# A change to a kernel

A Trainium2 kernel in raw Bass. Each change is traced through the code before it is run; then its result is given, and at the end why.

## The inputs

From the reference program:

~~~python
D_MODEL = 1024
BATCH = 1
SEQ = 128
DEPTH = 2
DEC_BATCH = 1
DEC_SEQ = 512
PAST_LEN = 256
GRID_W = 64
HEAD_DIM = 64
MIX_W = D_MODEL
H_A = 6
A_W = H_A * HEAD_DIM
H_B = 6
KV_B = 2
B_W = H_B * HEAD_DIM
H_C = 4
DIFF_HD = 32
C_W = H_C * 2 * DIFF_HD
CONV_W = 3
CHUNK = 64
Q_BLOCK = 128
ROPE_THETA = 10000.0
D_FF = 2816
N_EXP = 8
TOP_K = 2
D_FF_E = 1408
N_DENSE = (DEPTH + 1) // 2
N_MOE = DEPTH // 2
EPS = 1e-6
SPLIT_SIZES = (3 * A_W, A_W, 2 * H_A, 2 * H_A, B_W, KV_B * HEAD_DIM, KV_B * HEAD_DIM, C_W, C_W, C_W)
IN_COLS = 3 * A_W + A_W + 4 * H_A + B_W + 2 * KV_B * HEAD_DIM + 3 * C_W
kernel_name = 'hymba_deltanet_gqa_diff_dit_step'
~~~

The reference program's inputs, by name, type and shape:

~~~text
x_prompt: float32 [1, 128, 1024]
x_sample: float32 [1, 512, 1024]
state_delta: float32 [1, 2, 2, 6, 64, 64]
cache_gqa_k: float32 [1, 2, 256, 2, 64]
cache_gqa_v: float32 [1, 2, 256, 2, 64]
cache_diff_k: float32 [1, 2, 256, 4, 2, 32]
cache_diff_v: float32 [1, 2, 256, 4, 64]
c: float32 [1, 1024]
c_ctx: float32 [1024]
ada_w: float32 [2, 1024, 6144]
ada_b: float32 [2, 6144]
norm_mix: float32 [2, 1024]
norm_ffn: float32 [2, 1024]
w_in: float32 [2, 1024, 2968]
conv_w: float32 [2, 3, 1152]
dn_a_log: float32 [2, 2, 6]
dn_dt_bias: float32 [2, 2, 6]
dn_norm: float32 [2, 64]
gqa_q_norm: float32 [2, 64]
gqa_k_norm: float32 [2, 64]
diff_lambda: float32 [2, 4, 32]
diff_norm: float32 [2, 64]
w_out: float32 [2, 1024, 1024]
ffn_w_gu: float32 [1, 1024, 5632]
ffn_w_down: float32 [1, 2816, 1024]
moe_router: float32 [1, 1024, 8]
moe_w_gu: float32 [1, 8, 1024, 2816]
moe_w_down: float32 [1, 8, 1408, 1024]
final_norm: float32 [1024]
~~~

## The kernel

This version passes the check below. Parts that the changes do not touch are left out, as marked.

~~~python
import math
from contextlib import ExitStack, contextmanager
import numpy as np
import concourse.bass as bass
from concourse import mybir
F32 = mybir.dt.float32
I32 = mybir.dt.int32
U32 = mybir.dt.uint32
F32R = mybir.dt.float32r
ACT = mybir.ActivationFunctionType
ALU = mybir.AluOpType
AX = mybir.AxisListType
P = 128
D = 1024
KC = D // P
T = 640
NT = T // P
DEPTH = 2
HD = 64
HA = 6
# ... lines 21 to 33 left out
NE = 8
# ... lines 35 to 45 left out
class Chain:
    def __init__(self, eng, sem):
        self.eng, self.sem, self.n = eng, sem, 0
    def __call__(self, ins, wait=True):
        self.n += 1
        ins.then_inc(self.sem, 1)
        if wait:
            self.eng.wait_ge(self.sem, self.n)
@contextmanager
def stage(nc, names):
# ... lines 56 to 59 left out
    nc.clear_and_free_semaphores(list(sems.values()))
# ... lines 61 to 63 left out
def bcast_last(ap, n):
    return ap.unsqueeze(2).to_broadcast([ap.shape[0], ap.shape[1], n])
class Split:
    def __init__(self, k, scope, name, width, raw_slots, slots, tiles, sources, used=lambda n: ("w_used", n + 1),
# ... lines 68 to 78 left out
        count = [0] * raw_slots
# ... lines 80 to 100 left out
    def split_hi(self, act, s, n):
# ... lines 102 to 104 left out
        if n >= self.slots:
            sem, value = self.used(n - self.slots)
            act.wait_ge(s[sem], value)
        act.copy(self.hi[:, n % self.slots, 0:w], self.raw[:, q, 0:w]).then_inc(s["w_hi"], 1)
# ... lines 109 to 113 left out
class Kernel:
# ... lines 115 to 118 left out
        self.ps = ctx.enter_context(nc.psum_tensor("ps", [P, 8, 512], F32))
# ... lines 120 to 134 left out
    def prologue(self):
        nc, i, ps = self.nc, self.i, self.ps
# ... lines 137 to 140 left out
        with ExitStack() as scope:
# ... lines 142 to 146 left out
            modr = sb("mod_row", [P, 2, 512])
            cond = sb("cond_wide", [P, KC, 32])
# ... lines 149 to 153 left out
            with stage(nc, names) as (block, s):
# ... lines 155 to 181 left out
                def _(pool):
                    pool.memset(cond[:], 0.0).then_inc(s["cleared"], 1)
                @block.tensor
                def _(pe):
# ... lines 186 to 200 left out
                    pe.wait_ge(s["cond"], 1)
                    for q in range(NQ + 1):
                        if q < NQ:
                            if q >= 2:
                                pe.wait_ge(s["mod_row"], q - 1)
# ... lines 206 to 217 left out
                        if q:
                            pe.wait_ge(s["mod_row"], q)
# ... lines 220 to 226 left out
                def _(act):
                    act.wait_ge(s["cols_out"], 2)
                    act.wait_ge(s["cleared"], 1)
                    act.activation(cond[:, :, 0:2].rearrange("p k s -> p s k"),
                                   self.cols[:, 96:112].rearrange("p (s k) -> p s k", s=2),
                                   ACT.Silu).then_inc(s["cond"], 1)
# ... lines 233 to 237 left out
                    for q in range(NQ):
# ... lines 239 to 241 left out
                        act.copy(modr[:, q % 2, :], ps[:, q % 2, :]).then_inc(s["mod_row"], 1)
                @block.vector
                def _(dve):
# ... lines 245 to 260 left out
                    for q in range(NQ):
                        dve.wait_ge(s["mod_col"], q + 1)
                        dve.tensor_tensor(self.mod[:].rearrange("p l m k s -> p (l m k) s")[:, 16 * q:16 * q + 16, :]
# ... lines 264 to 266 left out
                                          .to_broadcast([P, 4, 4, 2]), ALU.add).then_inc(s["mod_sum"], 1)
# ... lines 268 to 275 left out
    def norm_programs(self, s, u, small, diag, mul, add, h=None, parts=None):
        ps, xT, sums = self.ps, self.xT, self.sums
# ... lines 278 to 280 left out
        def act_rest(act):
            for k in range(KC):
                act.wait_ge(s["scaled"], k + 1)
# ... lines 284 to 286 left out
                if parts:
                    act.wait_ge(s["moved"], 2 * k + 2)
                    act.copy(parts[0][:, k], u[:, k]).then_inc(s["n_hi"], 1)
# ... lines 290 to 292 left out
                dve.tensor_copy(small, sums[0]).then_inc(s["both"], 1)
                dve.wait_ge(s["both"], 1)
                dve.tensor_tensor(small, small, sums[1], ALU.add).then_inc(s["both"], 1)
# ... lines 296 to 303 left out
        def dve_rest(dve):
            dve.wait_ge(s["spread"], 1)
            halves = ps[:, 6:8, 0:T // 2]
            for k in range(KC + 1):
                if k < KC:
                    dve.tensor_tensor(u[:, k].rearrange("p (b n) -> p b n", b=2), xT[:, k].rearrange("p (b n) -> p b n", b=2), halves,
                                      ALU.mult).then_inc(s["scaled"], 1)
# ... lines 311 to 321 left out
        nc, i, ps = self.nc, self.i, self.ps
# ... lines 323 to 350 left out
    def in_proj(self, l, hhi, hlo):
        nc, i, ps, tm = self.nc, self.i, self.ps, self.tm
# ... lines 353 to 364 left out
        with ExitStack() as scope:
# ... lines 366 to 394 left out
            with stage(nc, names) as (block, s):
# ... lines 396 to 457 left out
                def _(pe):
# ... lines 459 to 471 left out
                    pe.wait_ge(s["scaled"], KC)
# ... lines 473 to 530 left out
                def _(act):
# ... lines 532 to 538 left out
                    for c in range(9):
# ... lines 540 to 543 left out
                        act.copy(pad[:, c + 1, at[1]:at[1] + T // 2 - P], ps[:, 2 * (c % 4), P:T // 2]).then_inc(s["fm_act"], 1)
                        if c:
                            silu(c - 1)
                    for q in range(20):
# ... lines 548 to 573 left out
                        if n < 3:
                            act.copy(tm[:, t, n * TMT:(n + 1) * TMT], ps[:, t, 0:TMT]).then_inc(s["tm_out"], 1)
# ... lines 576 to 585 left out
                def _(dve):
# ... lines 587 to 616 left out
                    qkv, bg, eg, glp = self.qkv, self.bg, self.eg, self.glp
# ... lines 618 to 667 left out
                    dve.tensor_tensor(eg[:, 1], eg[:, 1], bg[:, 0], ALU.mult).then_inc(s["half"], 1)
                    for j in range(2):
                        q = slice(64 * j, 64 * j + 64)
                        for a in range(2):
                            for half in range(2):
                                d = half ^ a
                                dve.tensor_copy(glp[q, a, :, 3 * d:3 * d + 3],
                                                eg[q, 2 + a, half].rearrange("p m (i j) -> p m i j", j=2)[:, :, :, j]
# ... lines 676 to 690 left out
    def delta_scan(self, l):
        nc, i, ps, qkv, bg = self.nc, self.i, self.ps, self.qkv, self.bg
        kqT, eg, glp, oA = self.kqT, self.eg, self.glp, self.oA
        W = HA * HD
        half_of = (slice(0, 64), slice(64, 128))
# ... lines 696 to 698 left out
        NU = len(units)
        SL = 3
        with ExitStack() as scope:
            def sb(name, shape, dt=F32):
                return scope.enter_context(nc.sbuf_tensor(f"{name}_{l}", shape, dt))
            MT = sb("MT", [P, NT, 2, HA, HD])
            AT = sb("AT", [P, NT, 2, HA, HD])
            XT = sb("XT", [P, 2, 2, HA, HD])
            F = sb("X_diag", [P, 2, 2, HA, HD])
            TF = sb("X_turned", [P, 2, HA, HD])
            Y = sb("Y", [P, 2, HA, HD])
            DT = sb("M_level", [P, 2, HA, HD])
            early = sb("G_decay", [P, 2 * D])
            G = early[:, 0:2 * W].rearrange("p (a h n) -> p a h n", a=2, h=HA)
# ... lines 713 to 719 stand in the diff
            z = sb("z", [P, 2, HA, HD])
            tq = self.rest[:, 1536:2304].rearrange("p (a h n) -> p a h n", a=2, h=HA)
            ob = sb("o_second", [P, NT, HA, HD])
            room = oA[:].rearrange("p t n -> p (t n)")
            tab = room[:, D:D + 512].rearrange("p (u n) -> p u n", u=2)
            cond = room[:, D + 512:D + 512 + 2 * KC + 32]
            prod = room[:, D + 560:D + 560 + 56 * 3]
            late = AT[:, 0:2].rearrange("p m a h n -> p (m a h n)")
            row = MT[:, 0].rearrange("p a h n -> p (a h n)")[:, 0:256]
            md, fd = self.diag_in, self.diag_out
            def ring(n):
                return early[:, n % SL * D:n % SL * D + D] if n % SL < 2 else room[:, 0:D] if n < 4 * KC else late[:, 0:D]
            def ox(q, t, a):
                return qkv[q, t, 0:HA, :] if a == 0 else ob[q, t]
            def tile(m, a, half):
                return m if a == half or m == 0 else NT - m
# ... lines 736 to 740 left out
            def pairs(ap):
                return ap.rearrange("p (i j) n -> p i j n", j=2)
            def v3(ap):
                return ap.rearrange("p (h d) -> p h d", d=HD)
            def head(ap, h, n=HD):
# ... lines 746 to 759 stand in the diff
                def _(sp):
                    sp.dma_start(tab[0:96], i["sub_tab"].rearrange("a n -> (a n)").partition_broadcast(96)).then_inc(s["tab_in"], 16)
                    for j in range(2):
                        sp.dma_start(S[64 * j:64 * j + 64, 1], i["state_delta"][0, l].rearrange(
                            "d (h j) k v -> j k d h v", j=2)[j]).then_inc(s["s_in"], 16)
                    def bring_out(n):
                        for a in range(2):
                            sp.wait_ge(s["turned"], 2 * n + a + 1)
                            sp.wait_ge(s["mt"], 2 * n + a + 1)
                            sp.dma_start(rows(md, n, a, 1, a), qkv[half_of[a], n, 0:HA, :]).then_inc(s["m_out"], 16)
                            sp.dma_start(rows(md, n, a, 1, 1 - a), MT[half_of[1 - a], n, a]).then_inc(s["m_out"], 16)
# ... lines 771 to 776 left out
                    def bring_blocks(p):
# ... lines 778 to 780 left out
                        for half in range(2):
                            sp.dma_start(F[half_of[half], p % 2].rearrange("p a h n -> p (a h) n"), rows(fd, p, 0, 2, half)
# ... lines 783 to 791 left out
                    for p in range(2, NT):
                        bring_blocks(p)
                        if p == 2:
                            sp.wait_ge(s["s_new"], 2)
                            for j in range(2):
                                sp.dma_start(self.o["state"][0, l].rearrange("d (h j) k v -> j k d h v", j=2)[j],
                                             S[64 * j:64 * j + 64, 0]).then_inc(s["s_out"], 16)
                    sp.wait_ge(s["s_out"], 32)
                @block.gpsimd
                def _(pool):
                    together = Chain(pool, s["o_pool"])
                    def log_decay(n, a):
                        if n:
                            pool.wait_ge(s["dec"], 2 * n + a - 1)
                        pool.tensor_tensor(G[:, a], bcast_mid(self.comp(K_U + a), HA), bcast_last(bg[:, 1, a, n, :], HD), ALU.mult
                                           ).then_inc(s["g"], 1)
                    def mask(n, a):
                        pool.wait_ge(s["at"], 2 * n + a + 1)
                        pool.tensor_tensor(AT[:, n, a], AT[:, n, a], bcast_mid(self.comp(K_U + a), HA), ALU.mult
                                           ).then_inc(s["atm"], 1)
                    def level(m, a, lev, sem):
                        pool.tensor_tensor(DT[:, a], MT[:, m, a], bcast_mid(self.comp(K_LV + 2 * lev + a), HA), ALU.mult
                                           ).then_inc(s[sem], 1)
                    def keys(sc, a):
                        if sc:
                            pool.wait_ge(s["upd"], 2 * (sc - 1) + a + 1)
                        for half, q in enumerate(half_of):
                            pool.tensor_tensor(kd[q, a], qkv[q, tile(sc, a, half), HA:2 * HA, :], bcast_last(eg[q, 1, a, sc, :], HD),
                                               ALU.mult).then_inc(s["kd"], 1)
                            pool.wait_ge(s["kd"], 4 * sc + 2 * a + half + 1)
                    def total(t, half):
                        d0, d1 = (ox(half_of[half], t, half), ox(half_of[half], NT - t, 1 - half))
                        together(pool.tensor_tensor(v3(oA[half_of[half], t, 0:AW]), d0, d1, ALU.add))
                    log_decay(0, 0)
                    log_decay(0, 1)
                    pool.memset(cond[:, 2 * KC:], 0.0).then_inc(s["cleared"], 1)
                    for n in range(NT):
                        if n + 1 < NT:
                            log_decay(n + 1, 0)
# ... lines 831 to 837 stand in the diff
                        pool.wait_ge(s["mt"], a + 1)
                        level(0, a, 0, "dt4")
                    keys(0, 0)
                    keys(0, 1)
                    for p in range(NT + 1):
                        sc = p - 1
                        lev, scan = p < NT, sc >= 0
# ... lines 845 to 848 left out
                        if scan and sc + 1 < NT:
# ... lines 850 to 854 left out
                        if scan and sc + 1 < NT:
                            keys(sc + 1, 1)
                        if sc == 3:
                            pool.wait_ge(s["ada_mm"], 4 * KC)
                            pool.wait_ge(s["sub"], 30)
                            pool.wait_ge(s["o_sum"], 8)
                            together(pool.tensor_tensor(v3(oA[:, 0, 0:AW]), ox(slice(0, P), 0, 0), ox(slice(0, P), 0, 1), ALU.add))
# ... lines 862 to 864 left out
                        if sc == 4:
                            pool.wait_ge(s["ada_mm"], NU * KC)
                            pool.wait_ge(s["o_sum"], 9)
# ... lines 868 to 870 left out
                def _(pe):
                    quads = ((0, 0), (1, 1), (0, 1), (1, 0))
                    def decay(n, a):
# ... lines 874 to 877 left out
                        for q in half_of:
                            mm = pe.matmul(decays[a][q], self.comp(K_SL + a)[q], flat(G[q, a]), start=True, stop=True)
                        mm.then_inc(s["dec"], 1)
                    def kk(n, a):
                        u = 2 * n + a
                        if u >= 2:
                            pe.wait_ge(s["at"], u - 1)
                        for i_ in range(3):
                            for j, half in quads:
                                q, t, at = half_of[j], tile(n, a, half), half_of[half]
# ... lines 888 to 911 stand in the diff
                        pe.wait_ge(s["xt"], 2 * u + 2)
                        for h in range(HA):
                            for q in half_of:
                                mm = pe.matmul(head(solved[q], h), XT[q, sc % 2, a, h], t1[q, a, h], start=True, stop=True)
                        mm.then_inc(s["xt1"], 1)
                    def grow(sc, a):
                        u = 2 * sc + a
                        pe.wait_ge(s["z"], u + 1)
                        pe.wait_ge(s["kd"], 2 * u + 2)
                        if u:
                            pe.wait_ge(s["s_new"], u)
                        for i_ in range(3):
                            for half, j in quads:
                                q, h = half_of[half], 2 * i_ + j
                                mm = pe.matmul(head(grown[half_of[j], half ^ a], i_), kd[q, a, h], z[q, a, h],
                                               start=True, stop=True)
                        mm.then_inc(s["upd"], 1)
                    def attend(sc, a):
                        u = 2 * sc + a
                        pe.wait_ge(s["tq"], u + 1)
# ... lines 932 to 938 stand in the diff
                            for half, q in enumerate(half_of):
                                mm = pe.matmul(head(levels[a][q], h), DT[q, a, h], first(F[:, p % 2], TF, a, half)[:, h], start=True, stop=True)
                        mm.then_inc(s[sem], 1)
                    def modulate(u, k):
                        if u >= NU:
                            return
                        n = KC * u + k
# ... lines 946 to 956 stand in the diff
                        if not 0 <= u < NU:
                            return
                        pe.wait_ge(s["mod_row"], u + 1)
                        if u:
                            pe.wait_ge(s["mod_sum"], u)
                        two = self.ident.rearrange("p (g r) -> p g r", g=4)[:, :, 0:2]
                        for c in range(2):
                            mm = pe.matmul(modt[:, 8 * c:8 * c + 8], row[:, c * P:(c + 1) * P], two, start=True, stop=True)
# ... lines 965 to 971 left out
                    for p in range(NT + 1):
                        sc = p - 1
                        lev, scan = p < NT, sc >= 0
                        if scan:
# ... lines 976 to 986 left out
                        if scan:
                            solve(sc, 0)
                        modulate(p, 2)
                        if lev:
                            for a in range(2):
                                pe.wait_ge(s["y4c"], 2 * p + a + 1)
                                for h in range(HA):
                                    for half, q in enumerate(half_of):
# ... lines 995 to 999 left out
                        if scan:
# ... lines 1001 to 1007 left out
                        if scan:
# ... lines 1009 to 1011 left out
                        if lev:
                            for a in range(2):
                                pe.wait_ge(s["y5c"], 2 * p + a + 1)
                                for h in range(HA):
                                    for half, q in enumerate(half_of):
                                        mm = pe.matmul(head(levels[a][q], h), Y[q, a, h], first(TF, F[:, p % 2], a, half)[:, h],
# ... lines 1018 to 1020 left out
                        if scan:
                            solve(sc, 1)
                        modulate(p, 7)
                        if scan:
# ... lines 1025 to 1027 left out
                        turn_row(NT)
                @block.scalar
                def _(act):
                    def values(sc, a):
                        if sc:
# ... lines 1033 to 1041 stand in the diff
                    def bring(n):
                        u, k = divmod(n, KC)
                        if u >= NU:
                            return
                        lay, m = units[u]
                        if n >= SL:
                            act.wait_ge(s["ada_mm"], n - SL + 1)
                        if n % SL == 2 and n >= 4 * KC:
                            act.wait_ge(s["av"], 4)
                        act.dma_start(ring(n), i["ada_w"][lay, k * P:(k + 1) * P, m * D:(m + 1) * D]
                                      ).then_inc(s[f"ada_in{n % SL}"], 16)
                    act.activation(cond[:, 0:2 * KC].rearrange("p (k s) -> p s k", s=2),
                                   self.cols[:, 96:112].rearrange("p (s k) -> p s k", s=2), ACT.Silu).then_inc(s["cond"], 1)
                    for n in range(NT):
                        for a in range(2):
                            u = 2 * n + a
                            act.wait_ge(s["dec"], u + 1)
                            if u >= 2:
# ... lines 1060 to 1068 stand in the diff
                    act.wait_ge(s["dec"], 2 * NT)
                    for n in range(SL):
                        bring(n)
                    for p in range(NT + 1):
                        sc = p - 1
                        lev, scan = p < NT, sc >= 0
                        if lev:
                            for a in range(2):
                                act.wait_ge(s["y4"], 2 * p + a + 1)
                                act.copy(flat(Y[:, a]), levels[a]).then_inc(s["y4c"], 1)
                        bring(KC * p + 3)
                        bring(KC * p + 4)
# ... lines 1081 to 1089 stand in the diff
                            for a in range(2):
                                act.wait_ge(s["y5"], 2 * p + a + 1)
                                act.copy(flat(Y[:, a]), levels[a]).then_inc(s["y5c"], 1)
                        if scan and sc + 1 < NT:
                            values(sc + 1, 0)
                        bring(KC * p + 8)
# ... lines 1096 to 1114 stand in the diff
                    product = Chain(dve, s["prod"])
                    def form_pair(n, a):
                        u = 2 * n + a
                        dve.wait_ge(s["dexp"], u + 1)
                        dve.tensor_tensor(DD[:, a], DD[:, a], bcast_last(bg[:, 0, a, n, :], HD), ALU.mult).then_inc(s["ddb"], 1)
# ... lines 1120 to 1122 left out
                        dve.tensor_tensor(pairs(MT[:, n, a]), kq[:, 0], pairs(DD[:, a]), ALU.mult).then_inc(s["mt"], 1)
                        dve.tensor_tensor(pairs(AT[:, n, a]), kq[:, 1], pairs(DD[:, a]), ALU.mult).then_inc(s["at"], 1)
                        dve.wait_ge(s["mt"], u + 1)
                        q = half_of[a]
# ... lines 1127 to 1137 left out
                    def substitute(b, k):
# ... lines 1139 to 1141 left out
                        part_k = prod[0:96, 0:(n1 - n0) * (15 - k) * k].rearrange("p (m r c) -> p m r c", m=n1 - n0, c=k)
                        product(dve.tensor_tensor(part_k, w[:, :, k + 1:16, k:k + 1].to_broadcast(size),
                                                  w[:, :, k:k + 1, 0:k].to_broadcast(size), ALU.mult))
                        dve.tensor_tensor(w[:, :, k + 1:16, 0:k], w[:, :, k + 1:16, 0:k], part_k, ALU.add).then_inc(s["sub"], 1)
                        dve.wait_ge(s["sub"], 15 * b + k + 1)
# ... lines 1147 to 1168 stand in the diff
                        u, st = 2 * sc + a, 1 if sc else 0
                        dve.wait_ge(s["upd"], u + 1)
                        dve.wait_ge(s["sdec"], u + 1)
                        w = S[:, st].rearrange("p d i v -> p d (i v)")
                        dve.tensor_tensor(w, w, grown, ALU.add).then_inc(s["s_new"], 1)
                    def answer(sc, a):
# ... lines 1175 to 1181 stand in the diff
                        lay, m = units[u]
                        dve.wait_ge(s["mod_col"], u + 1)
                        dve.tensor_tensor(self.mod[:, lay, m].rearrange("p (g c) s -> p g c s", g=4),
                                          modt.rearrange("p (c g s) -> p g c s", c=2, g=4),
                                          self.cols[:, 48 * lay + 8 * m:][:, 0:8].rearrange("p (g c) -> p g c", g=4).unsqueeze(3)
                                          .to_broadcast([P, 4, 2, 2]), ALU.add).then_inc(s["mod_sum"], 1)
# ... lines 1188 to 1199 left out
                    for p in range(NT + 1):
                        sc = p - 1
                        lev, scan = p < NT, sc >= 0
# ... lines 1203 to 1208 left out
                        if scan:
# ... lines 1210 to 1214 left out
                        if lev:
                            for a in range(2):
                                u = 2 * p + a
                                dve.wait_ge(s["p4"], u + 1)
                                dve.tensor_tensor(flat(F[:, p % 2, a]), flat(F[:, p % 2, a]), levels[a], ALU.subtract).then_inc(s["sub4"], 1)
# ... lines 1220 to 1233 left out
                        if lev:
                            for a in range(2):
                                u = 2 * p + a
                                dve.wait_ge(s["p5"], u + 1)
                                if p >= 2:
                                    dve.wait_ge(s["xt1"], u - 3)
# ... lines 1240 to 1249 left out
                    dve.wait_ge(s["o_sum"], 10)
                    for t, half in ((1, 0), (4, 1)):
                        q = half_of[half]
                        dve.tensor_tensor(v3(oA[q, t, 0:AW]), ox(q, t, half), ox(q, NT - t, 1 - half), ALU.add
                                          ).then_inc(s["o_dve"], 1)
    def attention(self, l):
        nc, i, ps, tm, mixed, oC = self.nc, self.i, self.ps, self.tm, self.mixed, self.oC
# ... lines 1257 to 1260 left out
        with ExitStack() as scope:
# ... lines 1262 to 1273 left out
            with ExitStack() as inner:
# ... lines 1275 to 1303 left out
                with stage(nc, names) as (block, s):
# ... lines 1305 to 1371 left out
                    def _(act):
# ... lines 1373 to 1389 left out
                        def bring_out(n):
# ... lines 1391 to 1397 left out
                            act.copy(kBlo[:, k0:k0 + P], bank[2][:, 0]).then_inc(s["out_b"], 1)
                            act.wait_ge(s["turned_c"], n + 1)
                            act.copy(kC[0:RC, 0:4, k0:k0 + P], bank[5][0:RC]).then_inc(s["out_ck"], 1)
# ... lines 1401 to 1430 left out
            NU, NKL = len(units), (PAST + 4 * P) // P
# ... lines 1432 to 1473 left out
            def ring(v, item):
                n = len(IN_RING) * v + IN_RING.index(item)
                return ps[:, RING + n % NRING, :]
# ... lines 1477 to 1514 left out
            def values(u, k):
                kind, h = units[u]
                c0 = VB0 + h // 3 * HD if kind == "B" else VC0 + h * HD
                if 1 <= k <= 2:
                    c0 -= VB0 if kind == "B" else VC0
                    return (cvB if kind == "B" else cvC)[:, k - 1, c0:c0 + HD]
                return tm[:, k - 2 if k else 0, c0:c0 + HD]
            with stage(nc, "scores least p_in inv2_in joined turned copied_act copied_dve pv o_sb o_turned o_out chain zeroed filled root inv gated"
# ... lines 1523 to 1560 left out
                def _(pe):
                    def scores(u, j):
# ... lines 1563 to 1567 left out
                        for t in tiles_of((m, t_)):
                            k0, k1 = (0, P) if t == 0 else (P, KEYS)
                            qs = slice(t * P, (t + 1) * P)
# ... lines 1571 to 1666 left out
                def _(dve):
# ... lines 1668 to 1681 left out
                    def out(u):
# ... lines 1683 to 1689 left out
                        dve.tensor_tensor(dst, po, bcast_last(w, HD), ALU.mult).then_inc(s["o_out"], 1)
# ... lines 1691 to 1730 left out
                def _(act):
# ... lines 1732 to 1749 left out
                    def bring(u, j):
# ... lines 1751 to 1753 left out
                        act.copy(place(u, j), turned(u, j)).then_inc(s["copied_act"], 1)
                    def bring_out(u):
# ... lines 1756 to 1758 left out
                        act.copy(oT[:], ps[:, OB, 0:3 * P]).then_inc(s["o_sb"], 1)
# ... lines 1760 to 1794 left out
    def out_proj(self, l):
        nc, ps, mixed, oC = self.nc, self.ps, self.mixed, self.oC
        with ExitStack() as scope:
# ... lines 1798 to 1809 left out
            with stage(nc, "chain ms root copied o_sq o_gain o_done turned hi lo added sq acc summed ahead " + ws.names) as (block, s):
# ... lines 1811 to 1825 left out
                def _(dve):
# ... lines 1827 to 1842 left out
                    dve.tensor_tensor(mc, oC, dr[:].unsqueeze(3).to_broadcast([P, NT, HC, HD]), ALU.mult).then_inc(s["o_done"], 1)
# ... lines 1844 to 1851 left out
                def _(act):
                    def upper(n):
                        t, g = n % NT, n // NT
                        act.wait_ge(s["turned"], n + 1)
                        act.copy(self.mhi[:, 4 * g:4 * g + 4, t * P:(t + 1) * P], block_of(n)).then_inc(s["hi"], 1)
# ... lines 1857 to 1923 left out
    def reserve(self, width):
        self.ahead = ExitStack()
        return self.ahead.enter_context(self.nc.sbuf_tensor(f"w_ahead_{self.nc.next_id()}", [P, 2, width], F32, side="right"))
    def square_programs(self, s, acc, sqr, first):
        ps = self.ps
# ... lines 1929 to 1951 left out
        for a, b, half, j in PIECES:
# ... lines 1953 to 1964 left out
    def experts(self, l, pos, w):
        nc, i, ps, xT = self.nc, self.i, self.ps, self.xT
# ... lines 1967 to 1971 left out
        NU, PW, SMALL = 6, 2048, 64
# ... lines 1973 to 1993 left out
        with ExitStack() as scope:
# ... lines 1995 to 2025 left out
            key0, key, wide, high = (sb(n, [P, NE]) for n in ("key_first", "key", "wide_block", "high_block"))
# ... lines 2027 to 2045 left out
            def count(name, r, off=0, ahead=0):
# ... lines 2047 to 2123 left out
            def wait_used(eng, r, n):
                if n < 0:
# ... lines 2126 to 2128 left out
                    if kind == "d":
                        eng.wait_ge(s["dn"], count("units", r, u + 1 - NU))
                    else:
                        eng.wait_ge(s["gu"], count("tiles", r))
# ... lines 2133 to 2136 left out
                else:
                    eng.wait_ge(s["dn"], count("units", r, u + 1))
            def wait_raw_free(eng, r, n):
                if is_first(r) and n < 0:
                    return
                eng.wait_ge(s["w_hi"], count("pieces", r, n + 1))
                eng.wait_ge(s["w_lo"], count("pieces", r, n + 1))
                if isinstance(r, int) and size(r - 1 if n < 0 else r) == 192:
# ... lines 2145 to 2147 left out
                    else:
                        eng.wait_ge(s["dn"], count("units", r - 1 if n < 0 else r, u + 1))
            with stage(nc, names) as (block, s):
# ... lines 2151 to 2156 left out
                def _(sp):
# ... lines 2158 to 2184 left out
                    def feed(r):
                        sp.wait_ge(s["h_turned"], count("groups", r, 0, 1))
# ... lines 2187 to 2200 left out
                def _(pe):
# ... lines 2202 to 2236 left out
                    mm.then_inc(s["count"], 1)
# ... lines 2238 to 2257 left out
                    def multiply(r, u, tile):
# ... lines 2259 to 2261 left out
                        if u == 0:
                            pe.wait_ge(s["h_lo"], count("groups", r, 0, 1) if last else count("groups", r, 2))
# ... lines 2264 to 2279 left out
                        for k in range(KC):
                            if k == 0 or k == 4 and u < NU - 1:
                                pe.wait_ge(s["w_lo"], count("pieces", r, at("g", u, k // 4) + 1))
# ... lines 2283 to 2302 left out
                    def down(r, u, tile):
                        c = size(r)
                        pe.wait_ge(s["a_lo"], unit_done(r, u))
                        pe.wait_ge(s["w_lo"], count("pieces", r, at("d", u) + 1))
                        if u == 0 and not is_first(r):
                            pe.wait_ge(s["y_act"], count("rounds", r))
                            pe.wait_ge(s["y_dve"], count("rounds", r))
                        for b in range(blocks_of(u)):
                            st, sp_ = u == 0 and b == 0, u == NU - 1 and b == blocks_of(u) - 1
# ... lines 2312 to 2325 left out
                    def work(r):
# ... lines 2327 to 2329 left out
                        for u in range(NU):
# ... lines 2331 to 2339 left out
                            if u == NU - 3:
                                pe.wait_ge(s["blk_in"], count("blocks", r, PER["blocks"][next_size(r)], 1))
                                turn_group(coming[0])
                            if u == NU - 1:
                                for n, g in enumerate(coming[1:]):
                                    if n == 2:
                                        pe.wait_ge(s["h_lo"], count("groups", r, 1, 1))
# ... lines 2347 to 2356 left out
                def _(act):
                    act_root(act)
                    for k in ACT_CHUNKS:
                        act.wait_ge(s["scaled"], k + 1)
# ... lines 2361 to 2363 left out
                    for n in range(2 * NT):
# ... lines 2365 to 2369 left out
                        act.copy(htok[:, t, 512 * g:512 * g + 512], ps[:, TURN[n % 4], :]).then_inc(s["h_tok"], 1)
# ... lines 2371 to 2374 left out
                    def split(r, n, ahead=0):
# ... lines 2376 to 2378 left out
                        act.copy(part(whi, n), raw_piece(n)).then_inc(s["w_hi"], 1)
# ... lines 2380 to 2384 left out
                    def take(r, u, tile):
# ... lines 2386 to 2389 left out
                        if not (is_first(r) and u < 2):
                            act.wait_ge(s["dn"], count("units", r, u - 1))
                        act.copy(act_place(ahi, u, tile), act_turned(c, u, tile)).then_inc(s["a_hi"], 1)
                    def upper(r, c, m, ahead):
# ... lines 2394 to 2396 left out
                        act.wait_ge(s["h_turned"], count("groups", r, m + 1, ahead))
                        act.copy(group_place(hhi, g), turned_group(g)).then_inc(s["h_hi"], 1)
# ... lines 2399 to 2402 left out
                    def work(r):
# ... lines 2404 to 2427 left out
                        act.wait_ge(s["dn"], count("units", r, NU))
                        if not is_first(r):
                            act.wait_ge(s["y_free"], count("rounds", r))
# ... lines 2431 to 2441 left out
                def _(dve):
# ... lines 2443 to 2453 left out
                    for k in range(KC):
                        dve.tensor_tensor(u_[:, k].rearrange("p (b n) -> p b n", b=2), xT[:, k].rearrange("p (b n) -> p b n", b=2),
                                          ps[:, 6:8, 0:T // 2], ALU.mult).then_inc(s["scaled"], 1)
# ... lines 2457 to 2471 left out
                    dve.wait_ge(s["count"], 1)
# ... lines 2473 to 2628 left out
        nc, i, ps = self.nc, self.i, self.ps
# ... lines 2630 to 2736 left out
        nc, i, ps = self.nc, self.i, self.ps
# ... lines 2738 to 2860 left out
def shape_constants():
# ... lines 2862 to 2864 left out
    half, j, i_ = r // 64, r % 64, c % 64
# ... lines 2866 to 2872 left out
    row, col = (pos // 64).astype(np.float32), (pos % 64).astype(np.float32)
# ... lines 2874 to 2910 left out
~~~

## The check

Each version is built for the chip and then run in the instruction-level simulator with its race detector on. The run must end, and the outputs must be finite and agree with the reference within bounds. A version can fail by a data race, a semaphore race, a deadlock, NaN or inf, wrong values, a read of memory that it has not written, or a refusal by the build. The simulator fills memory that was never written with NaN and refuses most reads of bytes that still belong to an earlier tile.

## Change 1, to the kernel above

~~~diff
--- before.py
+++ after.py
@@ -713,7 +713,6 @@
             DD = early[:, 2 * W:4 * W].rearrange("p (a h n) -> p a h n", a=2, h=HA)
             inv = sb("sub_inv", [P, NT, 16, 16])
             S = sb("S", [P, 2, 2, 3, HD])
-            SB = self.rest[:, 0:1536].rearrange("p (s d i n) -> p s d i n", s=2, d=2, i=3)
             kd = sb("kd", [P, 2, HA, HD])
             vc = sb("v_both", [P, 2, HA, HD])
             t1 = sb("t1", [P, 2, HA, HD])
@@ -746,14 +745,17 @@
                 return ap[:, h * n:(h + 1) * n]
             forming = [ps[:, b:b + 2, 0:3 * P] for b in (0, 6)]
             decays = [ps[:, b, 0:W] for b in (2, 5)]
-            levels = [ps[:, 3 + a, 0:W] for a in range(2)]
-            asked, solved, grown = ps[:, 5, 0:W], ps[:, 6, 0:W], ps[:, 6:8, 0:3 * HD]
-            modp, modt = [ps[:, b, 0:256] for b in range(2)], ps[:, 2, 0:16]
+            levels = [ps[:, 4 + a, 0:W] for a in range(2)]
+            read_q, read_k = (ps[:, b:b + 2, 0:3 * HD].rearrange("p j (i n) -> p i j n", n=HD) for b in (2, 6))
+            solved, grown = ps[:, 6, 0:W], ps[:, 6:8, 0:3 * HD]
+            modp, modt = ps[:, 0, 0:256], ps[:, 1, 0:16]
             def first(x, y, a, half):
                 return (x if a == half else y)[half_of[half], a]
+            def by_pairs(ap):
+                return ap.rearrange("p (i j) -> p i j", j=2).unsqueeze(3).to_broadcast([P, 3, 2, HD])
             names = ("s_zero s_in s_out tab_in g dec dexp ddb kk mt at atm turned m_out c_in w_init sub prod "
                      "f_out f_in0 f_in1 t4 dt4 y4 y4c p4 sub4 t5 dt5 y5 y5c p5 xt "
-                     "v_both ks scaled t1 xt1 z qs tq sdec kd upd s_new wide av o_sum o_pool o_dve "
+                     "v_both ks scaled t1 xt1 z qs tq sdec kd upd s_new av o_sum o_pool o_dve "
                      "cleared cond ada_mm mod_row mod_col mod_sum mod_out " + " ".join(f"ada_in{q}" for q in range(SL)))
             with stage(nc, names) as (block, s):
                 @block.sync
@@ -831,7 +833,6 @@
                             log_decay(n + 1, 1)
                         if n == 0:
                             pool.memset(S[:, 0], 0.0).then_inc(s["s_zero"], 1)
-                            pool.memset(self.rest[:, 0:1536], 0.0).then_inc(s["s_zero"], 1)
                         mask(n, 0)
                         mask(n, 1)
                     for a in range(2):
@@ -888,24 +889,25 @@
                                 mm = pe.matmul(head(forming[a][at, j], i_, P), kqT[q, t, i_, 0, at], kqT[q, t, i_, :, at],
                                                start=True, stop=True)
                         mm.then_inc(s["kk"], 1)
-                    def read_state(sc, a, j, to, sem):
+                    def read_state(sc, a, w, to, sem):
                         for i_ in range(3):
-                            for half, q in enumerate(half_of):
-                                mm = pe.matmul(to[q, i_ * P:(i_ + 1) * P], kqT[:, tile(sc, a, half), i_, j, q],
-                                               SB[:, 1 if sc else 0, half ^ a, i_], start=True, stop=True)
+                            for j, half in quads:
+                                r, q = half_of[j], half_of[half]
+                                mm = pe.matmul(to[q, i_, j], kqT[r, tile(sc, a, half), i_, w, q], S[r, 1 if sc else 0, half ^ a, i_],
+                                               start=True, stop=True)
                         mm.then_inc(s[sem], 1)
                     def ask(sc, a):
                         u = 2 * sc + a
                         if u == 0:
-                            pe.wait_ge(s["s_zero"], 2)
+                            pe.wait_ge(s["s_zero"], 1)
                         else:
-                            pe.wait_ge(s["wide"], max(4, 2 * u))
-                            pe.wait_ge(s["z"], u)
                             pe.wait_ge(s["s_new"], u)
-                        read_state(sc, a, 0, solved, "ks")
+                        if u == 2:
+                            pe.wait_ge(s["s_in"], 32)
+                        read_state(sc, a, 0, read_k, "ks")
                         if u:
                             pe.wait_ge(s["o_sum"], u)
-                        read_state(sc, a, 1, asked, "qs")
+                        read_state(sc, a, 1, read_q, "qs")
                     def solve(sc, a):
                         u = 2 * sc + a
                         pe.wait_ge(s["t1"], u + 1)
@@ -932,7 +934,7 @@
                         pe.wait_ge(s["atm"], u + 1)
                         for h in range(HA):
                             for q in half_of:
-                                mm = pe.matmul(head(asked[q], h), AT[q, sc, a, h], z[q, a, h], start=True, stop=True)
+                                mm = pe.matmul(read_q[q, h // 2, h % 2], AT[q, sc, a, h], z[q, a, h], start=True, stop=True)
                         mm.then_inc(s["av"], 1)
                     def cross(p, a, sem):
                         for h in range(HA):
@@ -946,11 +948,11 @@
                         if n == 0:
                             pe.wait_ge(s["cond"], 1)
                             pe.wait_ge(s["cleared"], 1)
-                        if k == 0 and u >= 2:
-                            pe.wait_ge(s["mod_row"], u - 1)
+                        if k == 0 and u:
+                            pe.wait_ge(s["mod_row"], u)
                         pe.wait_ge(s[f"ada_in{n % SL}"], 16 * (n // SL + 1))
                         for g in range(4):
-                            mm = pe.matmul(modp[u % 2][32 * g:32 * g + 32], cond[:, 2 * k:2 * k + 32], ring(n)[:, g * 256:(g + 1) * 256],
+                            mm = pe.matmul(modp[32 * g:32 * g + 32], cond[:, 2 * k:2 * k + 32], ring(n)[:, g * 256:(g + 1) * 256],
                                            start=(k == 0), stop=(k == KC - 1))
                         mm.then_inc(s["ada_mm"], 1)
                     def turn_row(u):
@@ -1033,9 +1035,6 @@
                             act.wait_ge(s["t1"], 2 * (sc - 1) + a + 1)
                         for half, q in enumerate(half_of):
                             act.copy(vc[q, a], qkv[q, tile(sc, a, half), 2 * HA:3 * HA, :]).then_inc(s["v_both"], 1)
-                    def widen(count, st):
-                        for j, q in enumerate(half_of):
-                            act.copy(SB[q, st, :, :, HD * j:HD * j + HD], S[q, st]).then_inc(s["wide"], 1)
                     def bring_z(sc, a):
                         act.wait_ge(s["xt1"], 2 * sc + a + 1)
                         act.copy(z[:, a], v3(solved)).then_inc(s["z"], 1)
@@ -1060,9 +1059,6 @@
                                 act.wait_ge(s["at"], u - 1)
                             act.activation(flat(DD[:, a]), decays[a], ACT.Exp).then_inc(s["dexp"], 1)
                         if n == 2:
-                            act.wait_ge(s["s_zero"], 2)
-                            act.wait_ge(s["s_in"], 32)
-                            widen(0, 1)
                             values(0, 0)
                             values(0, 1)
                     act.wait_ge(s["at"], 2 * NT)
@@ -1081,9 +1077,6 @@
                         if scan:
                             bring_z(sc, 0)
                         bring(KC * p + 5)
-                        if scan:
-                            act.wait_ge(s["s_new"], 2 * sc + 1)
-                            widen(sc, 1 if sc else 0)
                         bring(KC * p + 6)
                         bring(KC * p + 7)
                         if lev:
@@ -1096,19 +1089,15 @@
                         if scan:
                             bring_z(sc, 1)
                         bring(KC * p + 9)
-                        if scan:
-                            if sc:
-                                act.wait_ge(s["s_new"], 2 * sc + 2)
-                                widen(sc, 1)
-                            if sc + 1 < NT:
-                                values(sc + 1, 1)
+                        if scan and sc + 1 < NT:
+                            values(sc + 1, 1)
                         if p < NU:
                             act.wait_ge(s["ada_mm"], KC * (p + 1))
                             if p:
                                 act.wait_ge(s["mod_col"], p)
                             else:
                                 act.wait_ge(s["dt5"], 2)
-                            act.copy(row, modp[p % 2]).then_inc(s["mod_row"], 1)
+                            act.copy(row, modp).then_inc(s["mod_row"], 1)
                         bring(KC * p + 10)
                 @block.vector
                 def _(dve):
@@ -1147,22 +1136,20 @@
                     def ask(sc, a):
                         u = 2 * sc + a
                         dve.wait_ge(s["ks"], u + 1)
-                        dve.tensor_tensor(t1[:, a], v3(solved), bcast_last(eg[:, 0, a, sc, :], HD), ALU.mult).then_inc(s["scaled"], 1)
+                        dve.tensor_tensor(pairs(t1[:, a]), read_k, by_pairs(eg[:, 0, a, sc, :]), ALU.mult).then_inc(s["scaled"], 1)
                         dve.wait_ge(s["v_both"], 2 * u + 2)
                         dve.wait_ge(s["scaled"], u + 1)
                         dve.tensor_tensor(t1[:, a], vc[:, a], t1[:, a], ALU.subtract).then_inc(s["t1"], 1)
                     def keep(sc, a):
                         u, st = 2 * sc + a, 1 if sc else 0
                         dve.wait_ge(s["qs"], u + 1)
-                        dve.tensor_tensor(tq[:, a], v3(asked), bcast_last(eg[:, 0, a, sc, :], HD), ALU.mult).then_inc(s["tq"], 1)
+                        dve.tensor_tensor(pairs(tq[:, a]), read_q, by_pairs(eg[:, 0, a, sc, :]), ALU.mult).then_inc(s["tq"], 1)
                         if u == 2:
                             dve.wait_ge(s["s_in"], 32)
                         elif u:
                             dve.wait_ge(s["s_new"], u)
                         else:
-                            dve.wait_ge(s["s_zero"], 2)
-                        if u:
-                            dve.wait_ge(s["wide"], max(4, 2 * u))
+                            dve.wait_ge(s["s_zero"], 1)
                         dve.tensor_tensor(S[:, st].rearrange("p d i v -> p (d i) v"), S[:, st].rearrange("p d i v -> p (d i) v"),
                                           bcast_last(glp[:, a, sc], HD), ALU.mult).then_inc(s["sdec"], 1)
                     def gather(sc, a):
@@ -1175,7 +1162,7 @@
                         u = 2 * sc + a
                         dve.wait_ge(s["av"], u + 1)
                         dve.wait_ge(s["tq"], u + 1)
-                        dve.tensor_tensor(ox(slice(0, P), sc, a), v3(asked), tq[:, a], ALU.add).then_inc(s["o_sum"], 1)
+                        dve.tensor_tensor(pairs(ox(slice(0, P), sc, a)), read_q, pairs(tq[:, a]), ALU.add).then_inc(s["o_sum"], 1)
                     def column(u):
                         if not 0 <= u < NU:
                             return
~~~

### Trace

1. Hunks in order.
- H1: the `SB` view of `self.rest[:, 0:1536]` is removed.
- H2: `levels` moves from banks 3,4 to 4,5. `asked` (bank 5) is replaced by `read_q` (banks 2,3). New `read_k` is on banks 6,7. `modp` is one bank, 0. `modt` moves from bank 2 to bank 1. `by_pairs` is added and `wide` dropped.
- H3: the second `s_zero` memset is removed.
- H4: `read_state` uses 64-row matmuls in `quads` order on `S`. PE `ask` drops the waits on `wide` and `z`, and adds `s_in` 32 at u == 2.
- H5: `attend` writes `read_q[q, h // 2, h % 2]`.
- H6: `modulate` waits `mod_row` ≥ u.
- H7 to H10: `widen` and ScalarE's waits on `s_zero`, `s_in` and `s_new` go. `row` is copied from `modp`.
- H11, H12: DVE `ask`, `keep` and `answer` read `read_k` and `read_q`. `keep` loses the `wide` wait.

2. Shapes and row tiles. `read_k` is `[P, 3, 2, 64]`, with j selecting the bank. `to[q, i_, j]` is 64 partitions by 64 columns. `kqT[r, ...]` and `S[r, ...]` both start at partition 64j, so each row tile j has its own bank in `read_state`. Head h = 2i + j agrees with the load `"d (h j) k v -> j k d h v"` and with `pairs`. In `attend` the row tile equals the output half q, so the two row tiles write different quadrants. Each DVE instruction has one PSUM input.

3. Counts. `s_zero` now has one increment and both waits are 1. `s_in` has two DMAs of 16 and the wait is the full 32. `S[:, 0]` is read at sc = 0 after `s_zero`. `S[:, 1]` is first read at u = 2 after `s_in` 32. No unwritten read follows from these.

4. Does `keep` overwrite `S[:, st]` while PE still reads it? `keep(u)` waits `qs` ≥ u+1, raised by the last matmul of the second `read_state`. The Trainium skill, "TensorE: Matmul & The Clock Gate", states that matmuls start and end in program order, so the `ks` matmuls are finished too. In the other direction, PE `ask(u)` waits `s_new` ≥ u, raised by the add in `gather(u-1)`. Both directions are closed by these waits.

5. The removed `pe.wait_ge(s["z"], u)`: can `read_k` overwrite bank 6 before `act.copy(z[:, a], v3(solved))` of u-1 ends? For u = 1: `s_new` ≥ 1 comes from `gather(0,0)`, which waits `upd` ≥ 1. That comes from `grow(0,0)`, which waits `z` ≥ 1. For u = 9: `s_new` 9, `upd` 9, `z` 9. The chain covers the removed wait. It also covers `gather`'s read of `grown` on banks 6 and 7.

6. Bank 7 is new for DVE `ask`. `grow(u)` writes it after `z` ≥ u+1, which follows `xt1`, `solve`, `t1` ≥ u+1 and `scaled` ≥ u+1. The DVE read of `read_k` has therefore finished. At u = 0, banks 6,7 were `forming[1]`, as bank 6 was before; the new part is bank 7 of the same operand `kq`.

7. `read_q` in steady state. `ask(u)` waits `o_sum` ≥ u before writing, `attend` waits `tq` ≥ u+1, and `answer` waits `av`. These three waits hold for any bank. The first write, u = 0 at p = 1, meets old users of banks 2 and 3. Bank 2 was `decays[0]`, last read by the Exp at n = 4. `ask(0)` has only `s_zero`, but PE has passed trip p = 0, with `pe.wait_ge(s["y4c"], 2 * p + a + 1)`. ScalarE raises `y4c` only after `act.wait_ge(s["at"], 2 * NT)`. `at` 10 follows `dexp` 10 through `form_pair`. Bank 3 had no user in the forming phase. The `at` wait orders it.

8. `levels[1]` now sits on bank 5, which was `decays[1]` in the forming phase. The first writer is the `y4` group at p = 0. The last reader is `act.activation(flat(DD[:, a]), decays[a], ACT.Exp)` at n = 4, a = 1, raising `dexp` 10. Does PE know `dexp` 10 before that write? The printed PE waits of the forming phase stop short: `kk(4,1)` has u = 9 and waits `at` ≥ 8, which implies only `dexp` 8. Before the change, bank 5 was first rewritten at p = 1, behind `y4c` as in step 7, so no earlier guard was needed.

9. The other producers. `dt4` comes from `level(0, a, 0, "dt4")` on GpSimd, after `pool.wait_ge(s["mt"], a + 1)` and after the loop that ends with `mask(4, 1)`. `mask(4,1)` has `pool.wait_ge(s["at"], 2 * n + a + 1)` = 10. So both `dt4` increments are issued after `at` 10, which implies `dexp` 10: `form_pair(4,1)` waits `dexp` ≥ 10 before the multiply that raises `at`. `cross` reads `DT[q, a, h]`, the output of `level`, so passing code must wait on `dt4` before these matmuls. The wait itself is in the left-out lines 976 to 986. If `cross` is the first writer of `levels` at p = 0, this data dependence orders bank 5. What fills `TF` (semaphore `t4`), and whether it uses a bank, is left out.

10. `modp` on bank 0 alone. `modulate(u, 0)` waits `mod_row` ≥ u. For u = 1 that is the copy at the end of ScalarE's trip p = 0, which waits `ada_mm` 8 and `dt5` 2. Both come from trip 0 of PE and GpSimd. `ada_mm` 8 needs `bring(0..7)`, all issued ahead of the copy. For u = 2 the copy in trip 1 waits `mod_col` ≥ 1, from `turn_row(0)`, and `ada_mm` 16. A cycle needs `turn_row(u-1)` to be issued after `modulate(u+1, 0)`. `act.copy(row, ...)` in trip p already required `mod_col` p, and `turn_row(u)` itself waits `mod_row` u+1, so `turn_row(p-1)` in trip p blocks on the same count as the new wait. The call sites are left out. ScalarE's trip-p work ahead of the copy depends on nothing of PE's trips after p, as far as printed. No cycle appears in the printed lines.

11. `modt` on bank 1, formerly half of `forming[0]`. `turn_row(0)` waits `mod_row` 1, which ScalarE raises after its `at` 10 wait. Later trips wait `mod_sum` ≥ u. Bank 1 has no other user now.

12. Removed ScalarE waits. `widen`'s `s_new` waits guarded `S` and `SB`. `values` keeps `t1`. `bring` overwrites `late`, which is `AT[:, 0:2]`, under `av` 4 and `ada_mm`. The output DMA of `S[:, 0]` waits `s_new` 2, and PE's last read of it, at u = 1, precedes that count through `qs` 2. The old skip of `widen` at sc = 0, a = 1 leaves no count behind.

13. Weighing. No printed line gives a certain fault. The riskiest new access is the first write of `levels[1]` onto bank 5 at p = 0, against the last Exp read. It is closed by `pool.wait_ge(s["at"], 2 * n + a + 1)` in `mask(4,1)` ahead of `dt4`, provided `cross` writes first. A bank-5 race through the unprinted `t4` path is the main remaining possibility, and a `mod_row` deadlock is second. The version is expected to pass.

Verdict before the run: it passes the check (chance of passing: 72 in 100).

### Result

The version passed the check. It also gave the right result on a Trainium2 chip.

## Why change 1 passed

A near version failed with a data race:

~~~text
PsumBankConflict: PSUM bank conflict (core 0): DVE READ(ps) and the earlier PE WRITE(ps) both use PSUM bank 5, partitions 0-31, and nothing orders them: the earlier instruction is PE instruction #1373 and engine DVE is only synchronized with PE instructions through #1364.
Prior Instruction I-2651 :  PE Matmult out=[dt.float32@ps_set+2880:[[4096, 64], [1, 64]]] in=[dt.float32@S_0_set+128:[[768, 64], [1, 64]], dt.float32@conv_in_out_0_set+640:[[6440, 64], [1, 64]]] start_tensor_calc=True stop_tensor_calc=True tile_size=(64, 64) tile_position=(0, 0) 
[cut]
~~~

From that version to this one:

~~~diff
--- before.py
+++ after.py
@@ -746,8 +746,8 @@
             forming = [ps[:, b:b + 2, 0:3 * P] for b in (0, 6)]
             decays = [ps[:, b, 0:W] for b in (2, 5)]
-            levels = [ps[:, 3 + a, 0:W] for a in range(2)]
-            read_k, read_q = (ps[:, 5:7, o:o + 3 * HD].rearrange("p j (i n) -> p i j n", n=HD) for o in (0, 3 * HD))
-            solved, grown = ps[:, 7, 0:W], ps[:, 6:8, 0:3 * HD]
-            modp, modt = [ps[:, b, 0:256] for b in range(2)], ps[:, 2, 0:16]
+            levels = [ps[:, 4 + a, 0:W] for a in range(2)]
+            read_q, read_k = (ps[:, b:b + 2, 0:3 * HD].rearrange("p j (i n) -> p i j n", n=HD) for b in (2, 6))
+            solved, grown = ps[:, 6, 0:W], ps[:, 6:8, 0:3 * HD]
+            modp, modt = ps[:, 0, 0:256], ps[:, 1, 0:16]
             def first(x, y, a, half):
                 return (x if a == half else y)[half_of[half], a]
@@ -949,9 +949,9 @@
                             pe.wait_ge(s["cond"], 1)
                             pe.wait_ge(s["cleared"], 1)
-                        if k == 0 and u >= 2:
-                            pe.wait_ge(s["mod_row"], u - 1)
+                        if k == 0 and u:
+                            pe.wait_ge(s["mod_row"], u)
                         pe.wait_ge(s[f"ada_in{n % SL}"], 16 * (n // SL + 1))
                         for g in range(4):
-                            mm = pe.matmul(modp[u % 2][32 * g:32 * g + 32], cond[:, 2 * k:2 * k + 32], ring(n)[:, g * 256:(g + 1) * 256],
+                            mm = pe.matmul(modp[32 * g:32 * g + 32], cond[:, 2 * k:2 * k + 32], ring(n)[:, g * 256:(g + 1) * 256],
                                            start=(k == 0), stop=(k == KC - 1))
                         mm.then_inc(s["ada_mm"], 1)
@@ -1098,5 +1098,5 @@
                             else:
                                 act.wait_ge(s["dt5"], 2)
-                            act.copy(row, modp[p % 2]).then_inc(s["mod_row"], 1)
+                            act.copy(row, modp).then_inc(s["mod_row"], 1)
                         bring(KC * p + 10)
                 @block.vector
~~~

The easiest break was the bank placement of `read_k` and `read_q`. PE `ask` raises `ks`, then writes `read_q`, behind at most `o_sum` ≥ u, which orders nothing of trip u's DVE work. DVE `ask` waits only `ks` ≥ u+1 before reading `read_k`, so that read overlaps the `qs` matmuls. The line `for b in (2, 6)` keeps them apart: `read_q` on banks 2,3, `read_k` on 6,7.

The near version built both from `ps[:, 5:7, o:o + 3 * HD]`, the same banks at different columns. The message's write is at +2880 = 5·512 + 320: bank 5, column 192 + 2·64, so `read_q[q, 2, 0]`, with `S_0_set` as operand. In `quads` order that is matmul 9 of the 12 in the `qs` group, and #1373 − #1364 = 9, which fits #1364 as the `ks` increment. The reader is likely DVE `ask`; it is cut from the message.

The rule comes from the Trainium skill, "PSUM — Partial Sum Buffer": two engines on one bank and quadrant collide even at disjoint columns, giving an error and wrong reads. The message applies it. Before the change, `solved` (bank 6) and `asked` (bank 5) were separate banks. The near version on a chip: not run.

The trace in hindsight. The forecast was right. The trace reached it without testing the deciding overlap: DVE's read of `read_k` during the `qs` matmuls. Step 1 recorded the disjoint banks, and steps 5 to 7 closed the other users, but step 13 named bank 5 as the riskiest access. Step 7 agrees with the printed views in "Bank 3 had no user in the forming phase": `forming` spans columns of banks 0,1 and 6,7, and `decays` is 2,5, so that holds. Steps 9 and 10 rested on left-out lines: the `dt4` wait, the `t4` path and the `turn_row` call sites. The pass settles both doubts for the check: no race on bank 5 and no `mod_row` deadlock.

To carry over. When PSUM views are re-placed and PE writes two groups back to back, check that the reader released by the first group's semaphore shares no bank and quadrant with the second group's output; different columns of one bank do not separate them.
